# A change to a kernel

A Trainium2 kernel in raw Bass. Each change is traced through the code before it is run; then its result is given, and at the end why.

## The inputs

From the reference program:

~~~python
D_MODEL = 1024
BATCH = 1
SEQ = 256
DEPTH = 2
GRID_W = 64
CTX_LEN = 256
ROPE_BASE = 10000.0
EPS = 1e-6
N_MOD = 6
N_EVEN = (DEPTH + 1) // 2
N_ODD = DEPTH // 2
ATTN_BLK = 128
CONV_W = 4
CONV_PAD = (2, 1)
MLA_HEADS = 8
MLA_NOPE = 64
MLA_ROPE = 32
MLA_QK = MLA_NOPE + MLA_ROPE
MLA_V = 64
MLA_Q_RANK = 384
MLA_KV_RANK = 256
LRU_WIDTH = 512
LRU_BLOCKS = 8
LRU_BLOCK_DIM = LRU_WIDTH // LRU_BLOCKS
LRU_C = 8.0
AB_IN = MLA_Q_RANK + MLA_KV_RANK + MLA_ROPE + 2 * LRU_WIDTH
AB_OUT = MLA_HEADS * MLA_V + LRU_WIDTH
SWA_HEADS = 8
SWA_KV_HEADS = 2
SWA_HD = 64
WINDOW = 128
SSD_HEADS = 8
SSD_HD = 64
SSD_INNER = SSD_HEADS * SSD_HD
SSD_STATE = 128
SSD_GROUPS = 2
SSD_CHUNK = 128
SSD_CONV_DIM = SSD_INNER + 2 * SSD_GROUPS * SSD_STATE
CD_IN = SWA_HEADS * SWA_HD + 2 * SWA_KV_HEADS * SWA_HD + SSD_INNER + SSD_CONV_DIM + 2 * SSD_HEADS
CD_OUT = SWA_HEADS * SWA_HD + SSD_INNER
N_EXPERTS = 32
N_GROUPS = 4
EXPERTS_PER_GROUP = N_EXPERTS // N_GROUPS
TOP_K = 2
~~~

The reference program's inputs, by name, type and shape:

~~~text
x: float32 [1, 256, 1024]
c: float32 [1, 1024]
ctx: float32 [1, 256, 1024]
c_ctx: float32 [1024]
ada_w: float32 [2, 1024, 6144]
ada_b: float32 [2, 6144]
norm1_g: float32 [2, 1024]
norm2_g: float32 [2, 1024]
ab_w_in: float32 [1, 1024, 1696]
ab_w_out: float32 [1, 1024, 1024]
mla_q_norm_g: float32 [1, 384]
mla_w_q_up: float32 [1, 384, 768]
mla_kv_norm_g: float32 [1, 256]
mla_w_kv_up: float32 [1, 256, 1024]
mla_q_head_g: float32 [1, 96]
mla_k_head_g: float32 [1, 96]
lru_conv_w: float32 [1, 4, 512]
lru_conv_b: float32 [1, 512]
lru_w_a: float32 [1, 2, 8, 64, 64]
lru_b_a: float32 [1, 2, 512]
lru_w_x: float32 [1, 2, 8, 64, 64]
lru_b_x: float32 [1, 2, 512]
lru_lambda: float32 [1, 2, 512]
cd_w_in: float32 [1, 1024, 2320]
cd_w_out: float32 [1, 1024, 1024]
swa_q_head_g: float32 [1, 64]
swa_k_head_g: float32 [1, 64]
swa_sink: float32 [1, 8]
ssd_conv_w: float32 [1, 4, 1024]
ssd_conv_b: float32 [1, 1024]
ssd_a_log: float32 [1, 2, 8]
ssd_dt_bias: float32 [1, 2, 8]
ssd_d: float32 [1, 2, 8]
ssd_norm_g: float32 [1, 512]
router_w: float32 [1024, 32]
router_b: float32 [32]
moe_w_gate: float32 [2, 32, 1024, 512]
moe_w_up: float32 [2, 32, 1024, 512]
moe_w_down: float32 [2, 32, 512, 1024]
~~~

## The kernel

This version passes the check below. Parts that the changes do not touch are left out, as marked.

~~~python
import numpy as np
from contextlib import ExitStack
import concourse.bass as bass
from concourse import mybir
F32 = mybir.dt.float32
I32 = mybir.dt.int32
U32 = mybir.dt.uint32
ALU = mybir.AluOpType
ACT = mybir.ActivationFunctionType
AX = mybir.AxisListType
P = 128
D = 1024
KC = D // P
SEQ = 256
NT = 4
LT = SEQ // P
T = NT * P
NMOD = 6
EPS = 1e-6
BANK = 512
QR, KVR, RP = 384, 256, 32
NH, NOPE, QK, VD = 8, 64, 96, 64
LRU = 512
TM = QR + KVR + RP
HD = 64
KVH = 2
ST = 128
NE, NG, EPG, TOPK, DE = 32, 4, 8, 2, 512
MB = 32
MAXB = [(n * TOPK) // MB + NE for n in (2 * SEQ, SEQ)]
# ... lines 31 to 35 left out
        self.engine, self.sem, self.n = engine, sem, 0
    def step(self, ins):
        self.n += 1
        ins.then_inc(self.sem, 1)
        self.engine.wait_ge(self.sem, self.n)
# ... lines 41 to 45 left out
def cut(region, offset, *dims):
    n = int(np.prod(dims))
    flat = region[:, offset:offset + n]
    if len(dims) == 1:
        return flat
    names = "abcd"[:len(dims)]
    spec = f"p ({' '.join(names)}) -> p {' '.join(names)}"
    return flat.rearrange(spec, **{k: v for k, v in zip(names[1:], dims[1:])})
class Core:
    def __init__(self, nc, ctx, ins, outs):
# ... lines 56 to 59 left out
        self.ring = [sb("ring0", 12288), sb("ring1", 12288)]
        self.x_flat = sb("x", NT * D)
        self.h_flat = sb("h", NT * D)
        self.ht_flat = sb("ht", NT * D)
        self.scr = sb("scratch", 15360)
        self.x = cut(self.x_flat, 0, NT, D)
        self.h = cut(self.h_flat, 0, NT, D)
        self.ht = cut(self.ht_flat, 0, KC, T)
        self.ident = sb("ident", P)
# ... lines 69 to 74 left out
        self.ps = [ctx.enter_context(nc.psum_tensor(f"bank{b}", [P, BANK], F32)) for b in range(8)]
        self.mod = nc.dram_tensor("mod", [2, 2 * NMOD * D], F32).ap()
        self.sorted_out = nc.dram_tensor("sorted_out", [(MAXB[0] + 1) * MB, D], F32).ap()
        self.act_chain = Chain(nc.scalar, self.sem("act_chain"))
        self.dve_chain = Chain(nc.vector, self.sem("dve_chain"))
        self.pool_chain = Chain(nc.gpsimd, self.sem("pool_chain"))
        self.stage_sems = []
    def sem(self, name):
        self.n_sem += 1
        handle = self.nc.alloc_semaphore(name=f"{name}_{self.n_sem}")
        self.stage_sems.append(handle)
        return handle
    def done_semaphores(self, keep):
        done = [x for x in self.stage_sems if x not in keep]
        self.stage_sems = list(keep)
        return done
    def bank(self, b, *dims):
        return cut(self.ps[b], 0, *dims)
class Modulation:
    CH = NMOD * D // BANK
    Q = P // 32
# ... lines 96 to 99 left out
        self.ring = [cut(r, at, KC, BANK) for r, at in ring]
        self.scales = [a for a, (_, ch) in enumerate(self.chunks) if ch // 2 % 3 == 1]
        self.bias = tables[:, 0:self.n * P]
# ... lines 103 to 110 left out
        step, v = self.c.dve_chain.step, self.c.nc.vector
# ... lines 112 to 116 left out
        layer, ch = self.chunks[a]
# ... lines 118 to 143 left out
        last = v.tensor_tensor(part, self.c.ps[bank][:, 0:P], part, ALU.add)
# ... lines 145 to 172 left out
    streams = [(c.ident[:], i["ident"]), (c.x[:, 0:LT, :], i["x"].rearrange("b (t p) d -> p (b t) d", p=P)),
               (c.x[:, LT:NT, :], i["ctx"].rearrange("b (t p) d -> p (b t) d", p=P))]
# ... lines 175 to 177 left out
    product, row_done, stored = c.sem("ada_product"), c.sem("ada_row_done"), c.sem("mod_stored")
    with nc.Block() as block:
        @block.sync
        def _(sp):
            sp.dma_start(cond[:, 0, :], i["c"].rearrange("b (p k) -> p (b k)", k=KC)).then_inc(cond_in, 16)
            sp.dma_start(cond[:, 1, :], i["c_ctx"].rearrange("(p k) -> p k", k=KC)).then_inc(cond_in, 16)
            for a in range(md.n):
                if a >= len(md.ring):
                    sp.wait_ge(product, a - len(md.ring) + 1)
                md.load_weights(sp, a, w_in[a])
            sp.wait_ge(row_done, md.n)
            md.store(sp, stored)
            sp.wait_ge(stored, 16 * md.Q * len(md.segments))
        @block.gpsimd
        def _(pool):
            md.preset_tables(preset)
        @block.scalar
        def _(act):
            act.wait_ge(cond_in, 32)
            nc.scalar.activation(md.silu[:, :, :], cond[:, :, :], ACT.Silu).then_inc(cond_ready, 1)
            act.wait_ge(preset, 2)
            md.load_tables(act, tables_in)
            for dst, src in vectors + streams:
                act.dma_start(dst, src).then_inc(loaded, 16)
            act.wait_ge(tables_in, 16 * md.n_loads)
            act.wait_ge(loaded, n_setup)
        @block.tensor
        def _(pe):
            pe.wait_ge(columns, 1)
            for a in range(md.n):
                pe.wait_ge(w_in[a], 16)
                md.product(a, a).then_inc(product, 1)
            pe.wait_ge(loaded, n_setup)
            nc.tensor.transpose(c.ps[4][:, 0:49], ab, c.ident[0:49, 0:49])
            nc.tensor.transpose(c.ps[4][:, 64:108], cd, c.ident[0:44, 0:44]).then_inc(rows_t, 1)
        @block.vector
        def _(dve):
            dve.wait_ge(cond_ready, 1)
            md.spread_columns(columns)
            dve.wait_ge(tables_in, 16 * md.n_loads)
            for a in range(md.n):
                dve.wait_ge(product, a + 1)
                md.finish(a, a, row_done)
            dve.wait_ge(rows_t, 1)
            c.dve_chain.step(nc.vector.tensor_copy(c.cols_ab[:], c.ps[4][:, 0:49]))
            c.dve_chain.step(nc.vector.tensor_copy(c.cols_cd[:], c.ps[4][:, 64:108]))
def mod_row(c, stream, layer, slot, n=1):
    at = (layer * NMOD + slot) * D
    return c.mod[stream, at:at + n * D].partition_broadcast(P)
def norm_stage(c, layer, half, tiles, prefetch=None, at=0):
    nc = c.nc
    streams = sorted({t // LT for t in tiles})
    W = LT * P
    ss, eps = c.stat[:, 0:NT], c.stat[:, NT:NT + 1]
    modcol = cut(c.scr, at, 2, 2, KC)
    cols_in, eps_set, means, roots, scaled, turned, act_evicted, dve_evicted = (
        c.sem(x) for x in ("mod_columns_in", "eps_set", "square_means", "roots_ready", "rows_scaled", "x_turned", "ht_even", "ht_odd"))
    with nc.Block() as block:
        @block.sync
        def _(sp):
            row = (layer * NMOD + 3 * half) * D
            for s in streams:
                sp.dma_start(modcol[:, s], c.mod[s, row:row + 2 * D].rearrange("(a p k) -> p a k", a=2, k=KC)).then_inc(cols_in, 16)
            if prefetch:
                prefetch(sp)
        @block.scalar
        def _(act):
            for s in streams:
# ... lines 246 to 250 left out
                of_stream = ss[:, s * LT:(s + 1) * LT]
                nc.scalar.activation(of_stream, of_stream, ACT.Sqrt, bias=eps).then_inc(roots, 1)
            act.wait_ge(cols_in, 16 * len(streams))
            for s in streams:
                for b in (0, 2):
                    act.wait_ge(turned, 4 * s + b + 1)
                    for k in (2 * b, 2 * b + 1):
                        last = nc.scalar.activation(c.ht[:, k, s * W:(s + 1) * W], c.bank(4 + b, 2, W)[:, k % 2, :], ACT.Identity,
                                                    bias=modcol[:, s, 0, k:k + 1], scale=modcol[:, s, 1, k:k + 1])
                    last.then_inc(act_evicted, 1)
        @block.vector
        def _(dve):
            step, v = c.dve_chain.step, nc.vector
            v.memset(eps, EPS).then_inc(eps_set, 1)
            for s in streams:
                of_stream = ss[:, s * LT:(s + 1) * LT]
# ... lines 267 to 279 left out
        def _(pe):
            for s in streams:
                for b in range(4):
                    if s > 0:
                        pe.wait_ge((act_evicted, dve_evicted)[b % 2], 2 * (s - 1) + b // 2 + 1)
                    for t in range(s * LT, (s + 1) * LT):
                        pe.wait_ge(scaled, t + 1)
                        for k in (2 * b, 2 * b + 1):
                            last = nc.tensor.transpose(c.bank(4 + b, 2, LT, P)[:, k % 2, t % LT, :], c.h[:, t, k::KC], c.ident[:])
                    last.then_inc(turned, 1)
# ... lines 290 to 294 left out
    nc, step = c.nc, c.dve_chain.step
# ... lines 296 to 298 left out
    nc, step = c.nc, c.dve_chain.step
# ... lines 300 to 312 left out
def conv_channels(c, dst, src, m, w_cols, b_col, width, streams=2):
    nc, step = c.nc, c.dve_chain.step
    out, src = dst[:, m, :].rearrange("p (s t) -> p s t", s=2)[:, 0:streams], src[:, m, 0:streams]
# ... lines 316 to 322 left out
def head_norm(c, w, g, sq, ss, heads, width, mean_ready, root_ready, n):
    nc, step = c.nc, c.dve_chain.step
    step(nc.vector.tensor_tensor(sq, w, w, ALU.mult))
    step(nc.vector.tensor_reduce(ss, sq, AX.X, ALU.add))
    nc.vector.tensor_scalar(ss, ss, 1.0 / width, EPS, ALU.mult, ALU.add).then_inc(mean_ready, 1)
# ... lines 328 to 332 left out
    nc, step = c.nc, c.dve_chain.step
# ... lines 334 to 343 left out
class MixerAB:
    def __init__(self, c):
        self.tm = cut(c.scr, 0, NT, TM)
        self.xrp = cut(c.scr, 2688, 4, 2, SEQ + 4)
        self.gr = cut(c.scr, 4768, 4, T)
# ... lines 349 to 357 left out
        self.rope_flat = c.h_flat[:, o + 2 * QK:o + 2 * QK + 64]
        self.lam = c.scr[:, 15264:15272]
        self.sp = [c.scr[:, 15272 + 8 * j:15280 + 8 * j] for j in range(3)]
        self.qt = cut(c.ht_flat, 0, NH, T)
        self.wo = cut(c.ring[1], 0, KC, D)
        self.v = cut(c.ring[1], 10240, NT, NH * VD)
        self.junk = c.ring[1][:, 8192:8192 + QR]
        self.xc, a0, gi0, th0, b0, self.hs = (cut(c.ring[0], 2048 * j, 4, T) for j in range(6))
        a1, gi1 = (cut(c.h_flat, 2048 * j, 4, T) for j in range(2))
        th1 = cut(c.scr, 13216, 4, T)
# ... lines 368 to 374 stand in the diff
def project_lru_stage(c, m, w_in):
    nc, i = c.nc, c.i
    S = c.sem
    cb = c.cols_ab
    NB = 4
    units = [(0, j, m.xrp[:, j, :, 2:2 + SEQ]) for j in range(4)]
    units += [(1, t, m.tm[:, t, 0:QR]) for t in range(NT)]
    units += [(2, j, m.gr[:, j, :]) for j in range(4)]
    units += [(3, t, m.tm[:, t, QR:TM]) for t in range(NT)]
    by_vector = range(4, 12)
    product, out_a, out_v = S("proj_product"), S("proj_copied_act"), S("proj_copied_dve")
# ... lines 386 to 389 left out
        S(x) for x in ("log_a_ready", "tanh_ready", "a_ready", "root_in_ready", "root_ready", "lru_gate_gelu"))
# ... lines 391 to 395 left out
    def source(u):
        dst = units[u][2]
        src = c.ps[u % NB][:, 0:int(np.prod(dst.shape[1:]))]
        return src.rearrange("p (a b) -> p a b", b=dst.shape[2]) if len(dst.shape) == 3 else src
    with nc.Block() as block:
        @block.sync
        def _(sp):
            sp.wait_ge(zeroed, 1)
            for d in range(2):
                for g, name in enumerate(("lru_w_a", "lru_w_x")):
                    for half in range(2):
                        src = i[name][0, d].rearrange("(j two) r q -> two r j q", two=2)[half]
                        sp.dma_start(m.wg[64 * half:64 * half + 64, d, g, :, 64 * half:64 * half + 64], src).then_inc(gates_in, 16)
            sp.wait_ge(product, 4)
# ... lines 410 to 413 left out
        def _(pool):
            nc.gpsimd.memset(c.scr[:, 11168:11168 + 2048], 0.0).then_inc(zeroed, 1)
            zero_pads(c, m.xrp, 4)
            pool.sem_inc(pads, 1)
        @block.tensor
        def _(pe):
            def project(u):
# ... lines 421 to 432 left out
                last.then_inc(product, 1)
# ... lines 434 to 450 left out
        def _(act):
            def copy_out(u):
                act.wait_ge(product, u + 1)
                nc.scalar.activation(units[u][2], source(u), ACT.Copy).then_inc(out_a, 1)
# ... lines 455 to 458 left out
            for n in range(16):
# ... lines 460 to 462 left out
                nc.scalar.activation(m.lru[d][g][:, j, :], c.ps[4 + n % 4][:], ACT.Sigmoid, bias=cb[:, col:col + 1]).then_inc(gated, 1)
# ... lines 464 to 480 left out
        def _(dve):
# ... lines 482 to 496 left out
            def scan(d):
# ... lines 498 to 500 left out
                turn = slice(None, None, -1) if d else slice(None)
                for stream in (1, 0):
                    cols = slice(stream * SEQ, (stream + 1) * SEQ)
# ... lines 504 to 543 left out
    S = c.sem
    lat_sum, lat_mean, lat_root, lat_norm, lat_turned, cq_t, ckv_t = (
        S(x) for x in ("latent_sums", "latent_mean", "latent_root", "latent_normed", "latent_turned", "cq_turned_copied", "ckv_turned_copied"))
    up, up_out, mean_r, root_r, head_ready, head_turned, head_copied = (
        S(x) for x in ("up_product", "up_copied", "head_mean", "head_root", "head_ready", "head_turned", "head_t_copied"))
    small_in, preset, tables_in, columns = S("mla_small_in"), S("mod_tables_preset"), S("mod_tables_in"), S("cond_columns")
# ... lines 550 to 553 left out
    ss = c.stat[:, 8:16]
    rows = [w.rearrange("p (h f) -> p h f", h=NH) for w in m.work]
# ... lines 556 to 576 left out
        def _(pool):
            md.preset_tables(preset)
            pool.wait_ge(preset, 2)
            md.load_tables(pool, tables_in)
# ... lines 581 to 653 left out
            def root(n):
                act.wait_ge(mean_r, n + 1)
                nc.scalar.activation(ss, ss, ACT.Sqrt).then_inc(root_r, 1)
# ... lines 657 to 703 left out
def attention_stage(c, units, qt, kt, v_of, scale, dst_t, p, pt, width, sink=None, mask=None, sp_work=None, md=None):
# ... lines 705 to 707 left out
    scored, masked, nmax_r, exp_r, p_ready, turned, pt_ready, product, out_r = (
        c.sem(x) for x in ("scored", "masked", "negative_max", "exp_done", "probs_ready", "probs_turned", "probs_t_copied", "pv_product", "attn_copied"))
# ... lines 710 to 719 left out
    with nc.Block() as block:
# ... lines 721 to 738 left out
        def _(pool):
            if md:
                md.preset_tables(preset)
                pool.wait_ge(preset, 2)
                md.load_tables(pool, tables_in)
        @block.tensor
        def _(pe):
# ... lines 746 to 751 left out
            def turn(u):
                pe.wait_ge(p_ready, u + 1)
                if u >= 2:
                    pe.wait_ge(pt_ready, u - 1)
                for k in keys(u):
                    last = nc.tensor.transpose(c.bank(4 + u % 2, 4, P)[:, k, :], p[:, u % 4, k * P:(k + 1) * P], c.ident[:])
                last.then_inc(turned, 1)
            def values(j):
# ... lines 760 to 767 left out
                last.then_inc(product, 1)
            score(0)
            score(1)
            for j in range(pairs):
# ... lines 772 to 778 left out
                if j in ada_after:
# ... lines 780 to 785 left out
                    md.product(a, 7).then_inc(ada_product, 1)
            values(pairs - 1)
        @block.scalar
        def _(act):
            def exponential(u):
# ... lines 791 to 793 left out
                if u >= 4:
                    act.wait_ge(turned, u - 3)
                nc.scalar.activation(p[:, s, k0 * P:T], c.ps[s][:, k0 * P:T], ACT.Exp, bias=nm[s], scale=scale,
                                     accum_out=rs[s]).then_inc(exp_r, 1)
                if sink is not None:
                    nc.scalar.activation(es[s], nm[s], ACT.Exp, bias=sink[:, h:h + 1]).then_inc(den_r, 1)
            exponential(0)
            exponential(1)
            for u in range(n):
                act.wait_ge(turned, u + 1)
                if u >= 4:
                    act.wait_ge(product, u // 2 - 1)
# ... lines 806 to 810 left out
        def _(dve):
            step = c.dve_chain.step
            def maximum(u):
# ... lines 814 to 830 left out
                dve.sem_inc(nmax_r, 1)
            def copy_out(j):
                h, t, _ = units[2 * j]
                dve.wait_ge(product, j + 1)
# ... lines 835 to 839 left out
            for u in range(n):
# ... lines 841 to 847 left out
                nc.vector.tensor_scalar(p[:, u % 4, k0 * P:T], p[:, u % 4, k0 * P:T], den, None, ALU.mult).then_inc(p_ready, 1)
# ... lines 849 to 851 left out
                if u % 2 and j:
                    copy_out(j - 1)
                    if j - 1 in ada_after:
                        if ada_after[j - 1] == 0:
                            dve.wait_ge(tables_in, 16 * md.n_loads)
# ... lines 857 to 898 stand in the diff
    def __init__(self, c, layer):
        self.layer = layer
        self.nt = nt = NT if layer == 0 else LT
        self.small_in = c.sem("router_in")
        self.rows_in = c.sem("mod_rows_in")
        self.gu_in = [c.sem(f"gate_up_in{j}") for j in range(RING)]
        self.down_in = [c.sem(f"down_in{j}") for j in range(RING)]
        self.semaphores = [self.small_in, self.rows_in, *self.gu_in, *self.down_in]
# ... lines 907 to 912 left out
        self.before = cut(c.scr, 320, 2, P)
        o = 576
        n = NT * NE
        self.sc, self.bi, self.oh0, self.oh1, self.oh, self.rank, self.tmp = (cut(c.scr, o + j * n, NT, NE) for j in range(7))
# ... lines 917 to 930 left out
        self.prior, self.spare = c.scr[:, 1960:1992], c.scr[:, 1992:2024]
        self.nb_col, self.key_col, self.prior_col, self.e_col, self.place_col, self.back_col = (c.scr[:, j:j + 1] for j in range(1950, 1956))
        self.modcol = cut(c.scr, 1868, 2, 2, KC)
        self.stack = c.scr[:, 1900:1932]
        self.steps = c.scr[:, 1932:1932 + nt * P // MB]
        self.eps = c.scr[:, 1948:1949]
        self.part = c.scr[:, 2448:2448 + T]
        self.pairs = cut(c.scr, 2448, 2, nt, NE)
        self.over = cut(c.scr, 2448, NE, nt * P // MB)
        self.rows = [cut(c.scr, 15360 - 2 * D * (nt // LT - s), 2, D) for s in range(nt // LT)]
        self.cur = cut(c.scr, 2960, 2, nt)
        self.hit = cut(c.scr, 2448, 2, nt, MB)
        self.pick = cut(c.scr, 2704, nt, MB)
        self.xt = cut(c.scr, 576, KC, MB)
        self.sg = c.scr[:, 832:832 + P]
        self.hm = c.scr[:, 960:960 + P]
        self.hmt = cut(c.scr, 1088, DE // P, MB)
        self.yb = [c.scr[j * MB:(j + 1) * MB, 1216:1216 + D] for j in range(YB)]
        tails = [flat[:, 2 * D + k * D:2 * D + (k + 1) * D] for flat in (c.x_flat, c.h_flat) for k in range(2)]
        places = [[c.ht_flat[:, k * D:(k + 1) * D] for k in range(DE // P)], tails]
        self.spare_down = {RING + a: (place, c.sem(f"spare_down_in{a}")) for a, place in enumerate(places[:1 + layer])}
# ... lines 952 to 1001 stand in the diff
            act.wait_ge(logits, 1)
# ... lines 1003 to 1026 stand in the diff
                for t in range(s * LT, (s + 1) * LT):
                    last = nc.tensor.matmul(c.bank(1, 16, NE)[:, t, :], m.part[:, t * P:(t + 1) * P], m.stack, start=True, stop=True)
            last.then_inc(logits, 1)
# ... lines 1030 to 1038 left out
            nc.tensor.matmul(c.ps[5][0:NE, 0:1], m.ahead[0:NE, :], m.before[0:NE, 1, 0:1], start=True, stop=True).then_inc(load_ranks, 1)
            pe.wait_ge(placed, 1)
            nc.tensor.matmul(c.bank(6, 3, NE), m.before[0:NE, 1, :], m.sums[0:NE, :, :], start=True, stop=True).then_inc(sums_ready, 1)
# ... lines 1042 to 1062 stand in the diff
            go(v.memset(m.oh_and_none[:, nt, :], 0.0))
            go(v.tensor_scalar(m.steps, m.count[:, 0:nt * P // MB], float(MB), None, ALU.mult))
# ... lines 1065 to 1067 left out
            for e, key in enumerate((3.0 * BIGKEY, -2.0 * BIGKEY, 2.0 * BIGKEY, -BIGKEY, BIGKEY)[0:RING + len(m.spare_down)]):
                go(v.memset(m.prior[:, e:e + 1], key))
            wait()
# ... lines 1071 to 1076 stand in the diff
                for g in range(NG):
                    go(v.max(m.top[:, t, g, :], m.bi[:, t, g * EPG:(g + 1) * EPG]))
# ... lines 1079 to 1139 left out
def load_matrix(c, m, sp, e, j, name):
    at = slice(e, e + 1) if isinstance(e, int) else bass.ds(e, 1)
    if name == "moe_w_down":
        dst, src, done = m.down[j], c.i[name].rearrange("l e (p k) n -> l p e (k n)", k=DE // P), m.down_in[j]
    else:
        dst, src, done = m.gu[j][:, int(name == "moe_w_up")], c.i[name].rearrange("l e (p k) n -> l p e (k n)", k=KC), m.gu_in[j]
    sp.dma_start(dst.rearrange("p k n -> p (k n)"), src[m.layer][:, at, :].rearrange("p e n -> p (e n)")).then_inc(done, 16)
def load_spare_down(c, m, sp, e):
    src = c.i["moe_w_down"].rearrange("l e (p k) n -> l e p (k n)", k=DE // P)[m.layer, e]
    place, done = m.spare_down[e]
    for half in range(2):
# ... lines 1151 to 1155 left out
        sp.dma_start(dst, src[:, lo * D:hi * D]).then_inc(done, 16)
# ... lines 1157 to 1162 left out
def load_rows(c, m, sp):
    for s in range(m.nt // LT):
        sp.dma_start(m.rows[s].rearrange("p a b -> p (a b)"), mod_row(c, s, m.layer, 3, 2)).then_inc(m.rows_in, 16)
# ... lines 1166 to 1170 left out
def experts_stage(c, m, used=()):
    nc, nt = c.nc, m.nt
    S = c.sem
    gathered, xt_ready, gu_product, silu_r, hm_ready, hmt_ready, y_product, y_copied = (
        S(x) for x in ("rows_gathered", "rows_turned", "gate_up_product", "silu_ready", "hidden_ready", "hidden_turned",
                       "down_product", "block_out_copied"))
# ... lines 1177 to 1212 left out
            def _(pool):
                nc.clear_and_free_semaphores(list(used))
# ... lines 1215 to 1313 left out
def combine_stage(c, m, layer, tiles, out=None):
    nc = c.nc
    gate_in, gathered, added = c.sem("moe_gate_in"), [c.sem(f"rows_gathered{t}") for t in tiles], c.sem("rows_added")
    stored = c.sem("out_stored")
    streams = sorted({t // LT for t in tiles})
    with nc.Block() as block:
        @block.sync
        def _(sp):
            for s in streams:
                sp.dma_start(m.gate[:, s, :], mod_row(c, s, layer, 5)).then_inc(gate_in, 16)
            if out is not None:
                for t in tiles:
                    sp.wait_ge(added, t + 1)
                    sp.dma_start(out[0, t * P:(t + 1) * P, :], c.x[:, t, :]).then_inc(stored, 16)
                sp.wait_ge(stored, 16 * len(tiles))
        @block.gpsimd
        def _(pool):
            for t in tiles:
                for k in range(TOPK):
                    pool.indirect_dma_start(m.pair[:, t, k, :], None, c.sorted_out,
                                            bass.IndirectOffsetOnAxis(ap=c.slot[:, k * NT + t:k * NT + t + 1], axis=0)
                                            ).then_inc(gathered[t], 16)
        @block.vector
        def _(dve):
            step = c.dve_chain.step
            dve.wait_ge(gate_in, 16 * len(streams))
            for t in tiles:
                dve.wait_ge(gathered[t], 32)
                y0, y1 = m.pair[:, t, 0, :], m.pair[:, t, 1, :]
                step(nc.vector.tensor_scalar(y0, y0, c.wsel[:, t:t + 1], None, ALU.mult))
                step(nc.vector.scalar_tensor_tensor(y0, y1, c.wsel[:, NT + t:NT + t + 1], y0, ALU.mult, ALU.add))
                step(nc.vector.tensor_tensor(y0, y0, m.gate[:, t // LT, :], ALU.mult))
                nc.vector.tensor_tensor(c.x[:, t, :], c.x[:, t, :], y0, ALU.add).then_inc(added, 1)
def combine_norm_stage(c, m, tiles, prefetch):
    nc = c.nc
    S = c.sem
    streams = sorted({t // LT for t in tiles})
    W = LT * P
    ss, eps = c.stat[:, 0:NT], c.stat[:, NT:NT + 1]
    modcol = cut(c.scr, 2 * D, 2, 2, KC)
    gate_in, gathered, weighed, added = S("moe_gate_in"), [S(f"rows_gathered{t}") for t in tiles], S("first_rows_weighed"), S("rows_added")
    cols_in, eps_set, means, roots, scaled, turned, act_evicted, dve_evicted = (
        S(x) for x in ("mod_columns_in", "eps_set", "square_means", "roots_ready", "rows_scaled", "x_turned", "ht_even", "ht_odd"))
    with nc.Block() as block:
        @block.sync
        def _(sp):
            for s in streams:
                sp.dma_start(m.gate[:, s, :], mod_row(c, s, m.layer, 5)).then_inc(gate_in, 16)
            row = (m.layer + 1) * NMOD * D
            for s in streams:
                sp.dma_start(modcol[:, s], c.mod[s, row:row + 2 * D].rearrange("(a p k) -> p a k", a=2, k=KC)).then_inc(cols_in, 16)
            for t in tiles:
                sp.wait_ge(gathered[t], 32)
            prefetch(sp)
        @block.gpsimd
        def _(pool):
            for t in tiles:
                for k in range(TOPK):
                    pool.indirect_dma_start(m.pair[:, t, k, :], None, c.sorted_out,
                                            bass.IndirectOffsetOnAxis(ap=c.slot[:, k * NT + t:k * NT + t + 1], axis=0)
                                            ).then_inc(gathered[t], 16)
# ... lines 1375 to 1382 left out
            def root(s):
                if s == 0:
                    act.wait_ge(eps_set, 1)
                act.wait_ge(means, (s + 1) * LT)
                of_stream = ss[:, s * LT:(s + 1) * LT]
                nc.scalar.activation(of_stream, of_stream, ACT.Sqrt, bias=eps).then_inc(roots, 1)
            def evict(s):
                for b in (0, 2):
                    act.wait_ge(turned, 4 * s + b + 1)
                    for k in (2 * b, 2 * b + 1):
                        last = nc.scalar.activation(c.ht[:, k, s * W:(s + 1) * W], c.bank(4 + b, 2, W)[:, k % 2, :], ACT.Identity,
                                                    bias=modcol[:, s, 0, k:k + 1], scale=modcol[:, s, 1, k:k + 1])
                    last.then_inc(act_evicted, 1)
# ... lines 1396 to 1411 left out
            def add(t):
                dve.wait_ge(weighed, t + 1)
                y0, y1 = m.pair[:, t, 0, :], m.pair[:, t, 1, :]
                step(v.scalar_tensor_tensor(y0, y1, c.wsel[:, NT + t:NT + t + 1], y0, ALU.mult, ALU.add))
                step(v.tensor_tensor(y0, y0, m.gate[:, t // LT, :], ALU.mult))
                v.tensor_tensor(c.x[:, t, :], c.x[:, t, :], y0, ALU.add).then_inc(added, 1)
            def scale(s):
                of_stream = ss[:, s * LT:(s + 1) * LT]
                dve.wait_ge(roots, s + 1)
                step(v.reciprocal(of_stream, of_stream))
                for t in range(s * LT, (s + 1) * LT):
                    v.tensor_scalar(c.h[:, t, :], c.x[:, t, :], ss[:, t:t + 1], None, ALU.mult).then_inc(scaled, 1)
            def evict(s):
                for b in (1, 3):
                    dve.wait_ge(turned, 4 * s + b + 1)
                    for k in (2 * b, 2 * b + 1):
                        last = v.tensor_scalar(c.ht[:, k, s * W:(s + 1) * W], c.bank(4 + b, 2, W)[:, k % 2, :],
                                               modcol[:, s, 1, k:k + 1], modcol[:, s, 0, k:k + 1], ALU.mult, ALU.add)
                    last.then_inc(dve_evicted, 1)
# ... lines 1431 to 1442 left out
        def _(pe):
            for s in streams:
                for b in range(4):
                    if s > 0:
                        pe.wait_ge((act_evicted, dve_evicted)[b % 2], 2 * (s - 1) + b // 2 + 1)
                    for t in range(s * LT, (s + 1) * LT):
                        pe.wait_ge(scaled, t + 1)
                        for k in (2 * b, 2 * b + 1):
                            last = nc.tensor.transpose(c.bank(4 + b, 2, LT, P)[:, k % 2, t % LT, :], c.h[:, t, k::KC], c.ident[:])
                    last.then_inc(turned, 1)
# ... lines 1453 to 1465 left out
        self.y_t = cut(c.scr, 10432, 4, SEQ)
        self.tri = cut(c.scr, 11456, 4, 2 * P)
        self.y, self.sq = (cut(c.ring[1], at, 4, SEQ) for at in (9216, 10240))
        self.root = c.ring[1][:, 11264:11264 + SEQ]
        self.ones, self.eps, self.d_col = c.scr[:, 14912:15040], c.scr[:, 15040:15041], c.scr[:, 15041:15045]
# ... lines 1471 to 1475 left out
        self.alog, self.bias = c.scr[:, o + 272:o + 288], c.scr[:, o + 288:o + 304]
# ... lines 1477 to 1481 left out
        self.sp = [cut(c.scr, o + 128 + 64 * j, NT, 2 * SH) for j in range(3)]
# ... lines 1483 to 1490 left out
        self.wo = cut(c.ring[1], 0, KC, D)
        self.p = cut(c.ring[1], 8192, 4, T)
        self.pt = cut(c.ring[1], 10240, 4, 4, P)
        self.attn_t = cut(c.ht_flat, 0, 4, SEQ)
# ... lines 1495 to 1498 left out
    src, at = c.i["cd_w_in"].rearrange("o (p k) n -> p (o k) n", k=KC), 0
    for c0, cols in CHUNKS_CD[ch]:
        sp.dma_start(w[:, :, at:at + cols], src[:, :, c0:c0 + cols]).then_inc(w_in[ch % 3], 16)
        at += cols
def project_ssd_stage(c, m, w_in, used):
    nc, i = c.nc, c.i
    S = c.sem
    QUERY, XBC, GATE = 4, 6, 14
    units = [(0, t) for t in range(NT)] + [(1, t) for t in range(LT)] + [(2 + j // 4, j) for j in range(8)] + [(4, j) for j in range(4)]
    weights_in = [32, 16, 16, 48, 32]
    steps_in, side = S("ssd_steps_in"), S("cd_small_in")
    product, out_v, out_a, pads = S("proj_product"), S("proj_copied_dve"), S("proj_copied_act"), S("pads_zeroed")
    conv_r, u_ready, dt_e, dt_exp, a_exp, a_ready = S("conv_ready"), S("u_ready"), S("dt_ready"), S("dt_exp"), S("a_exp"), S("a_ready")
    xs_turned, xs_copied, cum_r, gram, gram_out, row_r, e_in, e_exp, m_ready, y_part, y_done = (
        S(x) for x in ("xs_turned", "xs_copied", "cumulated", "cb_product", "cb_masked", "row_broadcast", "exponent_ready", "decay_ready",
                       "mixer_ready", "pair_done", "y_done"))
# ... lines 1515 to 1518 left out
        S(x) for x in ("head_mean", "head_root", "head_ready", "head_turned", "head_t_copied", "queries_copied"))
    ss_k, ss_q = c.stat[:, 16:16 + NT * KVH], c.stat[:, 16 + NT * KVH:16 + NT * KVH + LT * NH]
    ss = c.stat[:, 16:16 + NT * KVH + LT * NH]
# ... lines 1522 to 1544 left out
    with nc.Block() as block:
# ... lines 1546 to 1561 left out
        def _(pool):
            zero_pads(c, m.xbp, 8)
            pool.sem_inc(pads, 1)
            nc.gpsimd.memset(m.ones, 1.0).then_inc(consts, 1)
            nc.gpsimd.memset(m.eps, EPS).then_inc(consts, 1)
            nc.clear_and_free_semaphores(used)
# ... lines 1568 to 1680 left out
        def _(act):
# ... lines 1682 to 1712 left out
            def copy_heads(b):
                act.wait_ge(head_turned, b + 1)
                src = c.bank(5, 4, P)[0:HD]
                if b < 2:
                    dst = m.kt[0:HD, :, 2 * b * P:(2 * b + 2) * P].rearrange("p h (t n) -> p t h n", t=2)
                    src = src.rearrange("p (t h) n -> p t h n", t=2)
# ... lines 1719 to 1736 left out
        def _(dve):
# ... lines 1738 to 1775 left out
            def norm_keys():
# ... lines 1777 to 1784 left out
                dve.sem_inc(head_ready, 1)
# ... lines 1786 to 1788 left out
            def turn_queries(t):
                turn_pairs(q_rows[:, t * NH:(t + 1) * NH], t, NH)
                dve.sem_inc(head_ready, 1)
            between = (square_queries, None, norm_keys, scale_queries, lambda: turn_queries(0), lambda: turn_queries(1), None, None)
            square_keys()
            for j in range(8):
                dve.wait_ge(out_a, j + 1)
                conv_channels(c, m.u, m.xbp, j, [c.cols_cd[:, 8 * w + j:8 * w + j + 1] for w in range(4)], c.cols_cd[:, 32 + j:33 + j], 4, wide(j))
                dve.sem_inc(conv_r, 1)
# ... lines 1798 to 1808 left out
            for i_g, g in enumerate((1, 0)):
# ... lines 1810 to 1814 left out
                c.dve_chain.wait()
                dve.sem_inc(gram_out, 1)
# ... lines 1817 to 1847 left out
            c.dve_chain.wait()
def program(nc, ins, outs):
    with ExitStack() as ctx:
# ... lines 1851 to 1854 left out
        last = Modulation(c, [(1, 6, Modulation.CH)], [(c.ring[0], j * KC * BANK) for j in range(3)],
                          c.ring[1][:, 8192:9216], c.ring[1][:, 9216:10240])
        first_stage(c, first)
        everyone = range(NT)
        mo = MoE(c, 0)
        m = MixerAB(c)
        w_in = [c.sem(f"ab_w_in{j}") for j in range(3)]
# ... lines 1862 to 1864 left out
        norm_stage(c, 0, 0, everyone, first_chunks)
        project_lru_stage(c, m, w_in)
        mla_stage(c, m, late)
        wo_in, zeros, cleared = c.sem("ab_wo_in"), c.sem("zeros_ready"), c.sem("spare_blocks_cleared")
# ... lines 1869 to 1875 stand in the diff
            for r in parts:
                n = min(P, rows - r)
                pool.dma_start(c.sorted_out[r:r + n, :], none[0:n, :]).then_inc(cleared, 16)
            pool.wait_ge(cleared, 16 * len(parts))
        units = [(h, t, 0 if t < LT else LT) for t in everyone for h in range(NH)]
        attention_stage(c, units, m.qt, lambda h: m.kt[:, h, :], lambda h, k: m.v[:, k, h * VD:(h + 1) * VD],
                        QK ** -0.5, m.attn_t, m.p, m.pt, QK, sp_work=loads, md=last)
        def first_weights(sp):
# ... lines 1884 to 1893 stand in the diff
            for ch in range(3):
                load_cd_chunk(c, sp, w_in, ch)
        combine_norm_stage(c, mo, everyone, first_chunks)
        mo = MoE(c, 1)
        m = MixerCD(c)
        project_ssd_stage(c, m, w_in, c.done_semaphores([*w_in, *mo.semaphores]))
        wo_in = c.sem("cd_wo_in")
        def loads(sp):
            sp.dma_start(m.wo, ins["cd_w_out"].rearrange("o (k p) n -> p (o k) n", p=P)).then_inc(wo_in, 16)
            load_expert(c, mo, sp, 0, 0)
            load_matrix(c, mo, sp, 2, 2, "moe_w_gate")
            load_spare_down(c, mo, sp, RING + 1)
            sp.wait_ge(wo_in, 16)
        units = [(h, t, 0) for t in range(LT) for h in range(NH)]
        attention_stage(c, units, m.qt, lambda h: m.kt[:, h // (NH // KVH), :],
                        lambda h, k: m.kv[:, k, KVH * HD + h // (NH // KVH) * HD:KVH * HD + (h // (NH // KVH) + 1) * HD],
                        HD ** -0.5, m.attn_t, m.p, m.pt, HD, sink=m.sink, mask=lambda t: (1 - t, m.far[:, t, :]), sp_work=loads)
# ... lines 1911 to 1918 stand in the diff
          "mla_w_q_up", "mla_kv_norm_g", "mla_w_kv_up", "mla_q_head_g", "mla_k_head_g", "lru_conv_w", "lru_conv_b",
          "lru_w_a", "lru_b_a", "lru_w_x", "lru_b_x", "lru_lambda", "cd_w_in", "cd_w_out", "swa_q_head_g",
          "swa_k_head_g", "swa_sink", "ssd_conv_w", "ssd_conv_b", "ssd_a_log", "ssd_dt_bias", "ssd_d", "ssd_norm_g",
          "router_w", "router_b", "moe_w_gate", "moe_w_up", "moe_w_down"]
def shape_constants():
# ... lines 1924 to 1933 left out
    one, none = np.ones((P, P), f), np.zeros((P, P), f)
# ... lines 1935 to 1953 left out
~~~

## The check

Each version is built for the chip and then run in the instruction-level simulator with its race detector on. The run must end, and the outputs must be finite and agree with the reference within bounds. A version can fail by a data race, a semaphore race, a deadlock, NaN or inf, wrong values, a read of memory that it has not written, or a refusal by the build. The simulator fills memory that was never written with NaN and refuses most reads of bytes that still belong to an earlier tile. The race detector takes semaphore waits and drains, with what follows from them, as order. Queue order serves between TensorE's matmuls and transposes, except in the row-tile case below; on another engine it does not order a compute instruction's write after an earlier compute instruction's read, whatever the distance. It also counts as data races, when nothing orders them, two engines on one PSUM bank and 32-partition quadrant, reads included; two matmuls from different row tiles of one tiling mode into one bank and quadrant; and two Pool instructions in which different Q7 cores both read or both write the same 16 partitions, the cores being counted from each operand's start partition. A wait on an engine's compute instruction covers its earlier compute instructions. Most reads of SBUF or PSUM bytes last written under another tensor's name are refused, padding included.

## Change 1, to the kernel above

~~~diff
--- before.py
+++ after.py
@@ -368,7 +368,7 @@
         self.lru = [(a0, gi0, th0, b0, self.hs), (a1, gi1, th1, self.xc, th1)]
         self.work = [c.scr[:, 2688 + j * NH * QK:2688 + (j + 1) * NH * QK] for j in range(2)]
         self.sq = c.ring[1][:, 8704:8704 + NH * QK]
-        self.attn_t = cut(c.h_flat, 0, 4, T)
+        self.attn_t = cut(c.scr, 6816, 4, T)
         self.p = cut(c.scr, 2688, 4, T)
         self.pt = cut(c.h_flat, 2048, 4, 4, P)
 CHUNKS_AB = [(TM, LRU), (0, QR), (TM + LRU, LRU), (QR, KVR + RP)]
@@ -857,42 +857,6 @@
                         dve.wait_ge(ada_product, ada_after[j - 1] + 1)
                         md.finish(ada_after[j - 1], 7, ada_done)
             copy_out(pairs - 1)
-def output_stage(c, layer, tiles, wo, halves, free, sp_work=None, pool_work=None):
-    nc = c.nc
-    gate_in, product, taken = c.sem("out_gate_in"), c.sem("out_product"), c.sem("out_added")
-    gates = [c.scr[:, free + s * D:free + (s + 1) * D] for s in range(2)]
-    tmp = c.scr[:, free + 2 * D:free + 2 * D + BANK]
-    streams = sorted({t // LT for t in tiles})
-    units = [(t, q) for t in tiles for q in range(2)]
-    with nc.Block() as block:
-        @block.sync
-        def _(sp):
-            for s in streams:
-                sp.dma_start(gates[s], mod_row(c, s, layer, 2)).then_inc(gate_in, 16)
-            if sp_work:
-                sp_work(sp)
-        if pool_work:
-            @block.gpsimd
-            def _(pool):
-                pool_work(pool)
-        @block.tensor
-        def _(pe):
-            for u, (t, q) in enumerate(units):
-                if u >= 4:
-                    pe.wait_ge(taken, u - 3)
-                for k in range(KC):
-                    src = halves[k // 4][:, k % 4, t * P:(t + 1) * P]
-                    last = nc.tensor.matmul(c.ps[u % 4][:], src, wo[:, k, q * BANK:(q + 1) * BANK], start=k == 0, stop=k == KC - 1)
-                last.then_inc(product, 1)
-        @block.vector
-        def _(dve):
-            dve.wait_ge(gate_in, 16 * len(streams))
-            for u, (t, q) in enumerate(units):
-                dve.wait_ge(product, u + 1)
-                cols = slice(q * BANK, (q + 1) * BANK)
-                c.dve_chain.step(nc.vector.tensor_tensor(tmp, c.ps[u % 4][:], gates[t // LT][:, cols], ALU.mult))
-                c.dve_chain.step(nc.vector.tensor_tensor(c.x[:, t, cols], c.x[:, t, cols], tmp, ALU.add))
-                dve.sem_inc(taken, 1)
 RING = 3
 YB = 4
 class MoE:
@@ -952,50 +916,70 @@
         self.semaphores += [done for _, done in self.spare_down.values()]
         self.pair = cut(c.scr, 4096, NT, 2, D)
         self.gate = cut(c.scr, 0, 2, D)
-def front_stage(c, m, tiles):
+def output_front_stage(c, m, tiles, wo, halves, gates_at, tmp_at, sp_work, pool_work=None, pool_done=None):
     nc, nt = c.nc, m.nt
     S = c.sem
-    cols_in, eps_set, means, roots, scaled, turned, ht_ready, h_ready = (
-        S(x) for x in ("mod_columns_in", "eps_set", "square_means", "roots_ready", "rows_scaled", "x_turned", "ht_ready", "h_ready"))
+    gate_in, product, taken = S("out_gate_in"), S("out_product"), S("out_added")
+    cols_in, eps_set, means, roots, scaled, turned, ht_ready, ht_odd, h_ready = (
+        S(x) for x in ("mod_columns_in", "eps_set", "square_means", "roots_ready", "rows_scaled", "x_turned", "ht_ready", "ht_odd", "h_ready"))
     part_logits, part_copied, logits, scored, chosen, ranked, stacked = (
         S(x) for x in ("part_logits", "part_copied", "router_logits", "router_scores", "experts_chosen", "ranks", "ident_stacked"))
     compared, load_ranks, placed, sums_ready = (S(x) for x in ("loads_compared", "load_ranks", "experts_placed", "places_summed"))
     streams = range(nt // LT)
+    last_stream = nt // LT - 1
     ss = c.stat[:, 0:NT]
     W = LT * P
+    gates = [c.scr[:, gates_at + s * D:gates_at + (s + 1) * D] for s in streams]
+    tmp = c.scr[:, tmp_at:tmp_at + BANK]
+    units = [(t, q) for t in tiles for q in range(2)]
     def spread(ap, n):
         return ap.unsqueeze(len(ap.shape)).to_broadcast([*ap.shape, n])
     with nc.Block() as block:
         @block.sync
         def _(sp):
+            for s in streams:
+                sp.dma_start(gates[s], mod_row(c, s, m.layer, 2)).then_inc(gate_in, 16)
             at = (m.layer * NMOD + 3) * D
             for s in streams:
                 sp.dma_start(m.modcol[:, s], c.mod[s, at:at + 2 * D].rearrange("(a p k) -> p a k", a=2, k=KC)).then_inc(cols_in, 16)
             load_router(c, m, sp)
+            sp_work(sp)
+            sp.wait_ge(product, len(units))
             load_gate_up(c, m, sp, 1, 1)
-            load_matrix(c, m, sp, 2, 2, "moe_w_gate" if m.layer == 0 else "moe_w_up")
+            sp.wait_ge(taken, len(units))
+            if m.layer == 0:
+                pool_done(sp)
+                load_matrix(c, m, sp, 2, 2, "moe_w_gate")
+            load_matrix(c, m, sp, 2, 2, "moe_w_up")
             sp.wait_ge(h_ready, nt)
             load_matrix(c, m, sp, 2, 2, "moe_w_down")
             sp.wait_ge(part_logits, len(streams))
             load_spare_down(c, m, sp, RING)
+        if pool_work:
+            @block.gpsimd
+            def _(pool):
+                pool_work(pool)
         @block.scalar
         def _(act):
-            for s in streams:
-                for t in range(s * LT, (s + 1) * LT):
-                    nc.scalar.activation(c.h[:, t, :], c.x[:, t, :], ACT.Square, scale=D ** -0.5, accum_out=ss[:, t:t + 1]).then_inc(means, 1)
-                if s == 0:
-                    act.wait_ge(eps_set, 1)
-                act.wait_ge(means, (s + 1) * LT)
-                of_stream = ss[:, s * LT:(s + 1) * LT]
-                nc.scalar.activation(of_stream, of_stream, ACT.Sqrt, bias=m.eps).then_inc(roots, 1)
-            act.wait_ge(cols_in, 16 * len(streams))
-            for s in streams:
-                for b in range(4):
+            def root(t):
+                act.wait_ge(taken, 2 * t + 2)
+                nc.scalar.activation(c.h[:, t, :], c.x[:, t, :], ACT.Square, scale=D ** -0.5, accum_out=ss[:, t:t + 1]).then_inc(means, 1)
+                act.wait_ge(means, t + 1)
+                nc.scalar.activation(ss[:, t:t + 1], ss[:, t:t + 1], ACT.Sqrt, bias=m.eps).then_inc(roots, 1)
+            def evict(s, banks):
+                for b in banks:
                     act.wait_ge(turned, 4 * s + b + 1)
                     for k in (2 * b, 2 * b + 1):
                         last = nc.scalar.activation(c.ht[:, k, s * W:(s + 1) * W], c.bank(4 + b, 2, W)[:, k % 2, :], ACT.Identity,
                                                     bias=m.modcol[:, s, 0, k:k + 1], scale=m.modcol[:, s, 1, k:k + 1])
                     last.then_inc(ht_ready, 1)
+            act.wait_ge(eps_set, 1)
+            act.wait_ge(cols_in, 16 * len(streams))
+            for t in tiles:
+                root(t)
+                if t == LT:
+                    evict(0, range(4))
+            evict(last_stream, (0, 2))
             for s in streams:
                 act.wait_ge(part_logits, s + 1)
                 nc.scalar.activation(m.part[:, s * W:(s + 1) * W], c.ps[3 * s][:, 0:W], ACT.Copy).then_inc(part_copied, 1)
@@ -1003,24 +987,47 @@
             nc.scalar.activation(m.sc[:, 0:nt, :], c.bank(1, 16, NE)[:, 0:nt, :], ACT.Sigmoid).then_inc(scored, 1)
         @block.tensor
         def _(pe):
-            for s in streams:
+            def project(u):
+                t, q = units[u]
+                if u >= 4:
+                    pe.wait_ge(taken, u - 3)
+                for k in range(KC):
+                    src = halves[k // 4][:, k % 4, t * P:(t + 1) * P]
+                    last = nc.tensor.matmul(c.ps[u % 4][:], src, wo[:, k, q * BANK:(q + 1) * BANK], start=k == 0, stop=k == KC - 1)
+                last.then_inc(product, 1)
+            def turn(t):
+                s = t // LT
+                pe.wait_ge(scaled, t + 1)
                 for b in range(4):
-                    if s > 0:
+                    if s > 0 and t % LT == 0:
                         pe.wait_ge(ht_ready, 4 * (s - 1) + b + 1)
-                    for t in range(s * LT, (s + 1) * LT):
-                        pe.wait_ge(scaled, t + 1)
-                        for k in (2 * b, 2 * b + 1):
-                            last = nc.tensor.transpose(c.bank(4 + b, 2, LT, P)[:, k % 2, t % LT, :], c.h[:, t, k::KC], c.ident[:])
-                    last.then_inc(turned, 1)
-            pe.wait_ge(m.small_in, 64)
-            for s in streams:
-                pe.wait_ge(ht_ready, 4 * s + 4)
+                    for k in (2 * b, 2 * b + 1):
+                        last = nc.tensor.transpose(c.bank(4 + b, 2, LT, P)[:, k % 2, t % LT, :], c.h[:, t, k::KC], c.ident[:])
+                    if t % LT == LT - 1:
+                        last.then_inc(turned, 1)
+            def part_product(s):
+                if s == last_stream:
+                    pe.wait_ge(ht_ready, 4 * s + 2)
+                    pe.wait_ge(ht_odd, 2)
+                else:
+                    pe.wait_ge(ht_ready, 4 * s + 4)
+                pe.wait_ge(taken, len(units) if s else 2 * nt - 3)
                 for i in range(KC // CB):
                     for q in range(CB):
                         k = q * (KC // CB) + i
                         last = nc.tensor.matmul(c.ps[3 * s][MB * q:MB * q + MB, 0:W], m.rw[:, k, :], c.ht[:, k, s * W:(s + 1) * W],
                                                 start=i == 0, stop=i == KC // CB - 1)
                 last.then_inc(part_logits, 1)
+            for t in tiles:
+                project(2 * t)
+                project(2 * t + 1)
+                if t:
+                    turn(t - 1)
+            pe.wait_ge(m.small_in, 64)
+            for s in range(last_stream):
+                part_product(s)
+            turn(nt - 1)
+            part_product(last_stream)
             pe.wait_ge(stacked, 1)
             for s in streams:
                 pe.wait_ge(part_copied, s + 1)
@@ -1042,21 +1049,24 @@
         @block.vector
         def _(dve):
             step, go, wait, v = c.dve_chain.step, c.dve_chain.go, c.dve_chain.wait, nc.vector
+            def add(u):
+                t, q = units[u]
+                dve.wait_ge(product, u + 1)
+                cols = slice(q * BANK, (q + 1) * BANK)
+                step(v.tensor_tensor(tmp, c.ps[u % 4][:], gates[t // LT][:, cols], ALU.mult))
+                step(v.tensor_tensor(c.x[:, t, cols], c.x[:, t, cols], tmp, ALU.add))
+                dve.sem_inc(taken, 1)
+            def scale(t):
+                dve.wait_ge(roots, t + 1)
+                step(v.reciprocal(ss[:, t:t + 1], ss[:, t:t + 1]))
+                v.tensor_scalar(c.h[:, t, :], c.x[:, t, :], ss[:, t:t + 1], None, ALU.mult).then_inc(scaled, 1)
+            def rows(t):
+                g = m.rows[t // LT]
+                dve.wait_ge(turned, 4 * (t // LT) + 4)
+                step(v.tensor_tensor(c.h[:, t, :], c.h[:, t, :], g[:, 1, :], ALU.mult))
+                v.tensor_tensor(c.h[:, t, :], c.h[:, t, :], g[:, 0, :], ALU.add).then_inc(h_ready, 1)
             v.memset(m.eps, EPS).then_inc(eps_set, 1)
             v.tensor_reduce(m.stack, c.ident[:].rearrange("p (q e) -> p e q", e=MB), AX.X, ALU.add).then_inc(stacked, 1)
-            for s in streams:
-                of_stream = ss[:, s * LT:(s + 1) * LT]
-                dve.wait_ge(roots, s + 1)
-                step(v.reciprocal(of_stream, of_stream))
-                for t in range(s * LT, (s + 1) * LT):
-                    v.tensor_scalar(c.h[:, t, :], c.x[:, t, :], ss[:, t:t + 1], None, ALU.mult).then_inc(scaled, 1)
-            dve.wait_ge(m.rows_in, 16 * len(streams))
-            for t in tiles:
-                g = m.rows[t // LT]
-                if t % LT == 0:
-                    dve.wait_ge(turned, 4 * (t // LT) + 4)
-                step(v.tensor_tensor(c.h[:, t, :], c.h[:, t, :], g[:, 1, :], ALU.mult))
-                v.tensor_tensor(c.h[:, t, :], c.h[:, t, :], g[:, 0, :], ALU.add).then_inc(h_ready, 1)
             dve.wait_ge(m.small_in, 64)
             go(v.memset(m.gs[:, :, :], -BIG))
             go(v.memset(m.zero, 0.0))
@@ -1071,6 +1081,27 @@
             for row, col in ((m.prior, m.prior_col), (m.count, m.e_col)):
                 step(v.tensor_tensor(m.spare[0:NE, :], row[0:NE, :], c.ident[0:NE, 0:NE], ALU.mult))
                 step(v.tensor_reduce(col[0:NE], m.spare[0:NE, :], AX.X, ALU.add))
+            dve.wait_ge(gate_in, 16 * len(streams))
+            for t in tiles:
+                add(2 * t)
+                if t:
+                    scale(t - 1)
+                if t == NT - 1:
+                    dve.wait_ge(m.rows_in, 16 * len(streams))
+                    rows(0)
+                    rows(1)
+                add(2 * t + 1)
+            scale(nt - 1)
+            dve.wait_ge(cols_in, 16 * len(streams))
+            for b in (1, 3):
+                dve.wait_ge(turned, 4 * last_stream + b + 1)
+                for k in (2 * b, 2 * b + 1):
+                    last = v.tensor_scalar(c.ht[:, k, last_stream * W:nt * P], c.bank(4 + b, 2, W)[:, k % 2, :],
+                                           m.modcol[:, last_stream, 1, k:k + 1], m.modcol[:, last_stream, 0, k:k + 1], ALU.mult, ALU.add)
+                last.then_inc(ht_odd, 1)
+            dve.wait_ge(m.rows_in, 16 * len(streams))
+            rows(nt - 2)
+            rows(nt - 1)
             dve.wait_ge(scored, 1)
             step(v.tensor_tensor(m.bi[:, 0:nt, :], m.sc[:, 0:nt, :], m.rb.unsqueeze(1).to_broadcast([P, nt, NE]), ALU.add))
             for t in range(nt):
@@ -1869,7 +1900,7 @@
         def loads(sp):
             sp.dma_start(m.wo, ins["ab_w_out"].rearrange("o (k p) n -> p (o k) n", p=P)).then_inc(wo_in, 16)
         def clear_spare_blocks(pool):
-            none, rows = c.h_flat[:, 3072:3072 + D], c.sorted_out.shape[0]
+            none, rows = c.scr[:, 3584:3584 + D], c.sorted_out.shape[0]
             nc.gpsimd.memset(none, 0.0).then_inc(zeros, 1)
             pool.wait_ge(zeros, 1)
             parts = range(NE * MB, rows, P)
@@ -1884,10 +1915,10 @@
             load_rows(c, mo, sp)
             load_expert(c, mo, sp, 0, 0)
             load_matrix(c, mo, sp, 1, 1, "moe_w_down")
-            load_matrix(c, mo, sp, 2, 2, "moe_w_up")
-        output_stage(c, 0, everyone, m.wo, (m.attn_t, m.gr), 0, first_weights, clear_spare_blocks)
-        used = c.done_semaphores(mo.semaphores)
-        front_stage(c, mo, everyone)
+        def blocks_cleared(sp):
+            sp.wait_ge(cleared, 16 * len(range(NE * MB, c.sorted_out.shape[0], P)))
+        used = c.done_semaphores([*mo.semaphores, wo_in, zeros, cleared])
+        output_front_stage(c, mo, everyone, m.wo, (m.attn_t, m.gr), 9216, 3072, first_weights, clear_spare_blocks, blocks_cleared)
         experts_stage(c, mo, used)
         w_in = [c.sem(f"cd_w_in{j}") for j in range(3)]
         def first_chunks(sp):
@@ -1911,8 +1942,7 @@
         def first_weights(sp):
             load_rows(c, mo, sp)
             load_matrix(c, mo, sp, 1, 1, "moe_w_down")
-        output_stage(c, 1, range(LT), m.wo, (m.attn_t, m.y_t), 0, first_weights)
-        front_stage(c, mo, range(LT))
+        output_front_stage(c, mo, range(LT), m.wo, (m.attn_t, m.y_t), 9216, 8192, first_weights)
         experts_stage(c, mo)
         combine_stage(c, mo, 1, range(LT), outs["out"])
 INPUTS = ["x", "c", "ctx", "c_ctx", "ada_w", "ada_b", "norm1_g", "norm2_g", "ab_w_in", "ab_w_out", "mla_q_norm_g",
~~~

### Trace

1. The hunks, in order.
 - `MixerAB.attn_t` moves from `h_flat` 0..2048 to `scr` 6816..8864.
 - `output_stage` is deleted: its semaphores `out_gate_in`, `out_product`, `out_added`, banks 0..3, `gates`, `tmp`.
 - `front_stage` becomes `output_front_stage`, with `gates` at 9216, `tmp`, and a reordered SP queue.
 - Act gets a per-tile `root` and a split `evict`.
 - PE gets `project`, `turn`, `part_product`, on banks 0..7.
 - DVE runs its constant setup first, then `add`, `scale`, `rows` and the odd banks' eviction with the new semaphore `ht_odd`.
 - In `program`, `none` moves to `scr` 3584..4608; slot 2's up matrix leaves `first_weights`; `blocks_cleared` is added; `used` is taken earlier with three more kept semaphores; both call sites change.

2. Map of `scr` in layer 0. `gr` is 4768..6816, since 4*512 = 2048. The new `attn_t` is 6816..8864, `gates` 9216..11264, `rows` 11264..15360, `tmp` 3072..3584, `none` 3584..4608. `part` and `over` end at 2960 and `cur` at 2976. Apart from `part` and `over`, which share their columns, these are pairwise disjoint, and `none` ends below `gr`.

3. Does the new `attn_t` hit `kt` during attention? `kt` is defined in omitted lines (349 to 357), so this is not settled directly. `p` is 2688..4736, `pt` is in `h_flat`, `qt` fills `ht_flat`, `v` and `wo` are in ring 1. `kt` needs 8*512 = 4096 columns. The span 11168..15264 is exactly that, just below `lam` at 15264. The rest, 6816..11168, is 4352 = 3*768 + 2*1024, exactly the query and key/value up-projection weights, dead after `mla_stage`. No printed line shows a conflict.

4. Why the move: Act's Square writes `c.h[:, t, :]` while PE still projects from `halves`. With `attn_t` out of `h_flat`, no projection operand is in `h_flat`. `pt`, there too, was last used in the previous block. `ht_flat` holds dead `qt` in layer 0. In layer 1, `MixerCD.attn_t` is `ht_flat` 0..1024, and evictions write `ht`. Is that a race? With nt = 2, `t == LT` never holds, so the only evictions follow `turned` >= 1, 2, 3, 4. PE increments it in `turn(1)`, after `project(0..3)`. Matmuls complete in program order by the Trainium skill's TensorE page, so those reads are over.

5. PE, layer 0, by hand. t=0: units 0, 1. t=1: units 2, 3, `turn(0)`. t=2: unit 4 needs `taken` 1, unit 5 needs 2, then `turn(1)` needs `scaled` 2. t=3: unit 6 needs 3, unit 7 needs 4, `turn(2)` needs `scaled` 3 and `ht_ready` 1..4. Then `part_product(0)`, `turn(3)`, `part_product(1)`.

6. DVE against that. t=2: `add(4)` needs product 5, issued before `turn(1)`; `scale(1)` needs `roots` 2; Act's `root(1)` needs `taken` 4, given by `add(3)`. Then `add(5)`. Act's `root(2)` needs `taken` 6, then `evict(0)` needs `turned` 4, from `turn(1)`. t=3: `add(6)`, `scale(2)` needs `roots` 3, which Act issued before its eviction. `rows(0)` and `rows(1)` need `turned` 4, already reachable without DVE. `add(7)` needs product 8, issued before `turn(2)`. No cycle appears. `root(3)` then gets `taken` 8, `scale(3)` gets `roots` 4, and `turn(3)` gets `scaled` 4.

7. Counts at the end. Layer 0 `ht_ready` is 4 + 2 = 6, and `part_product(1)` asks `4*1 + 2`. `ht_odd` is 2. `turned` reaches 8: Act asks 5 and 7, DVE asks 6 and 8. `h_ready` gets rows 0, 1, then 2, 3: 4 = nt. In layer 1 `ht_ready` is 2, asked 2; `t == NT - 1` never fires, and `rows(0)`, `rows(1)` run at the end. All agree.

8. Bank reuse. Bank 0 is last read by `add(4)`; `part_product(0)` waits `2*4 - 3 = 5`, which is unit 4's increment. Bank 3 is last read by `add(7)`, and the wait is 8. In layer 1 the wait is 1, covering unit 0. Logits then use bank 1, read by `add(1)`: `turn(1)` waits `scaled` 2, and `scale(1)` follows `add(3)`, whose operations were stepped. Closed. Banks 4..7: `turn(2)` overwrites only after `ht_ready` 1..4; the last stream's Act banks 4, 6 and DVE banks 5, 7 are disjoint, each read only after its own `turned` value. Later use of bank 5 follows `ht_odd`, and bank 6 follows `ht_ready`.

9. Statistics and `h`. Square writes `ss[:, t:t+1]` and scratch `h[t]`, then `means` t+1 is awaited before Sqrt. DVE's reciprocal waits `roots` t+1, is stepped, and then overwrites `h[t]`: ordered. `rows(t)` waits for the transposes through `turned`; those waited for `scaled`, so the unstepped `tensor_scalar` write is ordered too. `x[t]` is read by Act only after both halves are added. `tmp` is protected by `step` on both sides. `eps` is ordered by `eps_set`, `modcol` by `cols_in` on both evictors. The odd eviction has one PSUM tensor and two fp32 SBUF column scalars, a legal DVE form.

10. Moved DVE setup. It waits only for `small_in` 64, and `load_router` is issued by SP before any blocking wait. Some destinations are in omitted lines. What is printed lies below 2976, clear of `tmp`, `gr`, `attn_t` and `gates`.

11. SP loads. `load_gate_up(…1, 1)` replaces `wo` in ring 1, after product 8. Slot 2 appears to hold gate at 3072..7168 and up at 7168..11264 (3072 + 12288 = 15360), its definition being omitted. These cover `tmp`, `none`, `gr`, `attn_t` and `gates`. Product 8 closes PE reads, `taken` 8 closes DVE reads, and `pool_done` waits `cleared` 16*9 = 144, from `range(1024, 2080, 128)`, closing the DMA reads of `none`. The down matrix replaces `rows` only after `h_ready`. `gu_in[2]` still totals 32. The spare load into `ht_flat` waits for all `part_logits`.

12. Layer 1 placement. `tmp` 8192..8704, `gates` 9216..10240, `y_t` 10432..11456 and `rows` 13312..15360 are disjoint. The gate matrix loaded during attention, likely 3072..7168, is untouched. The up load waits for product 4 and `taken` 4. Spare slot 4 lies in the tails of `x_flat` and `h_flat`, beyond tiles 0 and 1.

13. Semaphores. `used` is built before the fused stage, so its own semaphores are absent. `wo_in`, `zeros`, `cleared` are kept, and Pool and SP still use the latter two in the fused stage; they leave at `project_ssd_stage`. The experts stage clears only semaphores of ended stages. Nothing in layer 0's printed lines waits on `wo_in`; the lines that would order it in attention are omitted, and the block boundary before the projection is unchanged.

14. Weighing. No certain fault follows from the printed lines. The riskiest new access is Act writing `ht` over layer 1's `attn_t`; it is closed by `last.then_inc(turned, 1)`, which comes after every projection on PE. The remaining risk is the omitted placement of `kt`, where the sizes fit. The forecast is a pass.

Verdict before the run: it passes the check (chance of passing: 87 in 100).

### Result

The version passed the check. It also gave the right result on a Trainium2 chip.

## Why change 1 passed

A near version failed with a data race:

~~~text
RaceCondition: Single-core race (core 0)
WRITE(sb_scratch) without proper synchronization with prior op READ(sb_scratch) that updates spare_blocks_cleared_83 to 128, but this WRITE only waited on spare_blocks_cleared_83 >= 0. Both are SDMA packets (numbered per (queue, engine) ring, over the whole run, in the order their producers registered them): prior is packets on SWDGE queue 0 (qPoolDynamic) engines 0,1,2,3,4,5,6,7,8,9,10,11,12,13,14,15 (#31 on engine 0); current is packets on HWDGE queue of SP (qSPDynamicHW) engines 0,1,2,3,4,5,6,7,8,9,10,11,12,13,14,15 (#78 on engine 0): different DMA queues, and nothing but a waited semaphore [cut]
[cut]
~~~

From that version to this one:

~~~diff
--- before.py
+++ after.py
@@ -917,5 +917,5 @@
         self.pair = cut(c.scr, 4096, NT, 2, D)
         self.gate = cut(c.scr, 0, 2, D)
-def output_front_stage(c, m, tiles, wo, halves, gates_at, tmp_at, sp_work, pool_work=None):
+def output_front_stage(c, m, tiles, wo, halves, gates_at, tmp_at, sp_work, pool_work=None, pool_done=None):
     nc, nt = c.nc, m.nt
     S = c.sem
@@ -949,4 +949,5 @@
             sp.wait_ge(taken, len(units))
             if m.layer == 0:
+                pool_done(sp)
                 load_matrix(c, m, sp, 2, 2, "moe_w_gate")
             load_matrix(c, m, sp, 2, 2, "moe_w_up")
@@ -1915,6 +1916,8 @@
             load_expert(c, mo, sp, 0, 0)
             load_matrix(c, mo, sp, 1, 1, "moe_w_down")
-        used = c.done_semaphores(mo.semaphores)
-        output_front_stage(c, mo, everyone, m.wo, (m.attn_t, m.gr), 9216, 3072, first_weights, clear_spare_blocks)
+        def blocks_cleared(sp):
+            sp.wait_ge(cleared, 16 * len(range(NE * MB, c.sorted_out.shape[0], P)))
+        used = c.done_semaphores([*mo.semaphores, wo_in, zeros, cleared])
+        output_front_stage(c, mo, everyone, m.wo, (m.attn_t, m.gr), 9216, 3072, first_weights, clear_spare_blocks, blocks_cleared)
         experts_stage(c, mo, used)
         w_in = [c.sem(f"cd_w_in{j}") for j in range(3)]
~~~

The weakest place is `scr` 3584..4608. `clear_spare_blocks` uses it as `none`, the source of nine Pool-queue DMAs. In the same block SP loads slot 2's gate matrix, whose destination by the layout is 3072..7168 (the definition of `m.gu` is left out).

`sorted_out` has 65*32 = 2080 rows, so `range(1024, 2080, 128)` gives 9 parts and a full count of 144. `pool_done(sp)` waits for 144 before `load_matrix(c, m, sp, 2, 2, "moe_w_gate")`. `taken` and `product` say nothing about these DMAs.

The near version lacks that wait. Its message names a `sb_scratch` read that raises `spare_blocks_cleared` to 128, the eighth DMA. The later SP write waited only for `>= 0`. The call that passes `blocks_cleared` is what differs. That the write is the gate load is likely, since the message gives only queues.

The rule is in the message, which accepts nothing but a waited semaphore between different DMA queues. The Trainium skill's DMA page agrees: only the completion semaphore orders DMAs.

The third hunk also keeps `wo_in`, `zeros` and `cleared` out of the list cleared in the experts stage; the near version left them in that list, and the printed part of its message does not speak of that.

The trace in hindsight. The forecast was right. Step 11 decided it: `cleared` 16*9 = 144 closes the DMA reads of `none` before slot 2's gate load, which is exactly what the near version lacked.

Step 2 is false in "`cur` at 2976": 2960 + 2*4 = 2968. Step 10 repeats 2976 as a bound, and the ranges stay disjoint. Step 14 named the `ht` writes as the riskiest access, while the access that failed in a near version was the one in step 11.

Step 3 inferred the place of `kt` and of the up-projection weights from sizes. Steps 10, 11 and 12 rested on omitted setup destinations and slot definitions. The pass on these schedules settles that none of those placements made a race there.

To carry over. When stages are fused and a weight load now shares a block with DMAs that read a scratch row on another queue, check that the load's issuing engine is ordered after those DMAs' completion, for example by waiting for their full completion count or for an increment issued after another engine's wait for it; a wait on compute progress that nothing orders after them does not cover them.
